# Two-layer bidirectional chunked delta-rule mixer with low-rank decays and gates

A Trainium2 kernel in Tile, and a series of changes to it. Each change is traced through the code, then its result is given.

The kernel traces Python generators (`prep_pair`, `inv`, `chain_half`, `gnorm`, `open_y`) and a main queue of projection units, and `run` interleaves them by a modelled clock kept in `E` and `rt`. A `yield` only tells `run` when to emit the generator's next instructions; reads and writes on the chip are ordered by semaphores generated from the access history of each buffer. Weights are split into high and low parts for TensorE, ScalarE does the transcendentals, VectorE most elementwise work, and GpSimd some memsets and subtractions. For each of `NP` = 8 pairs, `prep_pair` forms decays and keys for both directions `d`, `inv_half` inverts the chunk matrices in six levels, `chain_half` carries the state, and `gnorm` normalises and gates. Buffers are slots of tags, often one slot per tag, and everything runs inside `with tc.manual_schedule():`, so the emitted order decides which reader stands before which rewrite.

## The inputs

The reference program's inputs, by name, type and shape:

~~~text
x: float32 [1, 256, 2048]
c: float32 [1, 2048]
ctx: float32 [1, 256, 2048]
c_ctx: float32 [2048]
ada_w: float32 [2, 2048, 6144]
ada_b: float32 [2, 6144]
norm_g: float32 [2, 2048]
w_in: float32 [2, 2048, 10496]
tok_mu: float32 [2, 3, 1024]
decay_w0: float32 [2, 2, 1024]
decay_lora_b: float32 [2, 2, 64, 1024]
iclr_a0: float32 [2, 2, 1024]
iclr_lora_b: float32 [2, 2, 64, 1024]
key_k: float32 [2, 1024]
key_a: float32 [2, 2, 1024]
bonus_rk: float32 [2, 2, 16, 64]
gn_w: float32 [2, 1024]
gn_b: float32 [2, 1024]
vres_v0: float32 [1, 1024]
vres_lora_a: float32 [1, 2048, 32]
vres_lora_b: float32 [1, 32, 1024]
pool_w: float32 [2, 4, 256, 256]
pool_scale: float32 [2, 1024]
w_out_a: float32 [2, 1024, 2048]
w_out_b: float32 [2, 1024, 2048]
w_out: float32 [2, 2048, 2048]
final_g: float32 [2048]
~~~

## The kernel

This version passes the check below. Parts that the changes do not touch are left out, as marked.

~~~python
from contextlib import ExitStack
import concourse.bass as bass
import concourse.tile as tile
from concourse import mybir
from concourse._compat import with_exitstack
F32 = mybir.dt.float32
R32 = mybir.dt.float32r
F16 = mybir.dt.float16
U8 = mybir.dt.uint8
AF = mybir.ActivationFunctionType
ALU = mybir.AluOpType
L = 2
D = 2048
KD = D // 128
T = 512
TC = 256
NP = 8
CDEC = 0.6065306597126334
NORM_EPS = 1e-6
GN_EPS = 64 * 1e-5
SC = 1024.0
WR, WH, LA, SA = 4, 3, 5, 2
N1 = 2
AH, PACE = 400.0, 1500.0
V_MU, V_W0, V_A0, V_KK, V_KA, V_RK = 0, 24, 40, 56, 64, 80
V_GNW, V_GNB, V_PS, V_V0, V_NG, V_AB = 96, 104, 112, 120, 128, 144
NV = 192
X_OMU, X_HW0, X_HKA, X_OKA, X_HGN = 0, 24, 56, 72, 88
NX = 120
C_ID, C_BO, C_PC, C_CB, C_END = 0, 128, 256, 320, 322
M_CM, M_MM, M_END = 0, 128, 640
# ... lines 32 to 50 left out
):
    nc = tc.nc
    PS = bass.MemoryType.PSUM
    const = ctx.enter_context(tc.tile_pool(name="const", bufs=1))
    xn_p = ctx.enter_context(tc.tile_pool(name="xn", bufs=1))
    wr_p = ctx.enter_context(tc.tile_pool(name="wr", bufs=WR))
    wh_p = ctx.enter_context(tc.tile_pool(name="wh", bufs=WH))
    wl_p = ctx.enter_context(tc.tile_pool(name="wl", bufs=WH))
    ada_p = ctx.enter_context(tc.tile_pool(name="ada", bufs=1))
    dr_p = ctx.enter_context(tc.tile_pool(name="dr", bufs=1, space=bass.MemoryType.DRAM))
    pmm = ctx.enter_context(tc.tile_pool(name="pmm", bufs=2, space=PS))
    piv = ctx.enter_context(tc.tile_pool(name="piv", bufs=3, space=PS))
    pch = ctx.enter_context(tc.tile_pool(name="pch", bufs=2, space=PS))
    py = ctx.enter_context(tc.tile_pool(name="py", bufs=1, space=PS))
    d_vf = [dr_p.tile([128, T], F32, name=f"d_vf{p}") for p in range(NP)]
    d_mg = [[dr_p.tile([128, T], F32, name=f"d_mg{i}_{f}") for f in range(KD)] for i in range(2)]
    d_m1 = [dr_p.tile([128, T], F32, name=f"d_m1_{f}") for f in range(KD)]
    d_ya = [dr_p.tile([128, T], F32, name=f"d_ya{p}") for p in range(NP)]
    d_ga = [dr_p.tile([128, T], F32, name=f"d_ga{p}") for p in range(NP)]
    d_yb = [dr_p.tile([128, T], F32, name=f"d_yb{p}") for p in range(NP)]
    d_h1 = [dr_p.tile([128, TC], F32, name=f"d_h1_{f}") for f in range(KD)]
    cs_t = const.tile([128, C_END], F32, name="cs_t")
    pm_t = const.tile([128, 6, 2, 64], U8, name="pm_t")
    ve_t = const.tile([128, L, NV], F32, name="ve_t")
    fg_t = const.tile([128, KD], F32, name="fg_t")
    vx_t = const.tile([128, L, NX], F32, name="vx_t")
    id16 = const.tile([128, 64], F16, name="id16")
    smask = const.tile([128, 528], F16, name="smask")
    mm16 = const.tile([128, 512], F16, name="mm16")
    cm_r = const.tile([128, 128], R32, name="cm_r")
    bo_r = const.tile([128, 128], R32, name="bo_r")
    ones = const.tile([128, 128], F32, name="ones")
    eps_t = const.tile([128, 2], F32, name="eps_t")
    sv = const.tile([128, KD, 2], F32, name="sv")
    s_hl = const.tile([128, KD * 4 + 64], R32, name="s_hl")
    modv = const.tile([128, L, 3, KD, 2], F32, name="modv")
    n16 = const.tile([128, 8, 128], F16, name="n16")
    nlo = const.tile([128, 8, 128], F16, name="nlo")
# ... lines 89 to 91 left out
    V = lambda l, c: ve_t[:, l, c:c + 1]
    VX = lambda l, c: vx_t[:, l, c:c + 1]
    E = dict(pe=0.0, act=0.0, dve=0.0, pool=0.0, sp=0.0)
    rt = {}
    def nm(ap):
        return ap.tensor.name
    def rdy(*aps):
        return max(rt.get(nm(a), 0.0) for a in aps)
    def clk(eng, cost, o, ins, lag=60.0):
        t = E[eng]
        for a in ins:
            t = max(t, rt.get(nm(a), 0.0))
        t += cost
        E[eng] = t
        rt[nm(o)] = t + lag
    def size(ap):
        n = 1
        for s in ap.shape[1:]:
            n *= s
        return n
    def mm(out, lhsT, rhs, start=True, stop=True, dep=True):
        nc.tensor.matmul(out=out, lhsT=lhsT, rhs=rhs, start=start, stop=stop)
        n, m = size(rhs), size(lhsT)
        dt = lhsT.dtype
        if dt == F32:
            c = max(1.675 * n, 180 if m > 64 else 75)
        elif dt == R32:
            c = max(0.442 * n, 110)
        else:
            c = max(0.422 * n, 30)
        clk("pe", c, out, (lhsT, rhs) if dep else (), 180.0)
    def act(out, in_, func=AF.Copy, scale=1.0, bias=None):
        kw = {} if bias is None else dict(bias=bias)
        nc.scalar.activation(out=out, in_=in_, func=func, scale=scale, **kw)
        c = 90 + 0.84 * size(out) + 93 * ((not isinstance(scale, float)) + (bias is not None))
        if func in (AF.Sqrt, AF.Tanh, AF.Exp):
            c += 1280 * (table[0] != (func == AF.Sqrt))
            table[0] = func == AF.Sqrt
        clk("act", c, out, (in_,), 100.0)
    table = [False]
    ENG = {"dve": nc.vector, "pool": nc.gpsimd}
    def tt(out, a, b, op, eng="dve"):
        ENG[eng].tensor_tensor(out=out, in0=a, in1=b, op=op)
        clk(eng, 65 + (1.05 if eng == "dve" else 2.3) * size(out), out, (a, b), 100.0)
    def stt(out, a, s, b, op0, op1):
        nc.vector.scalar_tensor_tensor(out=out, in0=a, scalar=s, in1=b, op0=op0, op1=op1)
        clk("dve", 120 + 1.05 * size(out), out, (a, b), 100.0)
    def ts(out, a, s1, op0, s2=None, op1=None, eng="dve"):
        kw = {} if op1 is None else dict(op1=op1)
        ENG[eng].tensor_scalar(out=out, in0=a, scalar1=s1, scalar2=s2, op0=op0, **kw)
        clk(eng, 100 + (0.62 if eng == "dve" else 1.4) * size(out), out, (a,), 100.0)
    def cp(out, a, eng="dve"):
        ENG[eng].tensor_copy(out=out, in_=a)
        clk(eng, 65 + (0.8 if eng == "dve" else 3.4) * size(out), out, (a,), 100.0)
    def recip(x, n):
        for c in range(0, n, 128):
            nc.vector.reciprocal(out=x[:, c:c + 128], in_=x[:, c:c + 128])
            clk("dve", 870, x, (x,), 100.0)
    late, pend, fins = [], [], []
    def flush_fins():
        while fins:
            late.remove(fins[0])
            fins[0][1]()
    def later(t, fn):
        x = (t, fn)
        late.append(x)
        return x
    def do_late(force=False):
        i = 0
        while i < len(late):
            if force or late[i][0] <= E["pe"]:
                late.pop(i)[1]()
            else:
                i += 1
    def flush(tag=None, dram=None):
        for e in list(pend):
            if (tag is None and dram is None) or (tag and e[0] == tag) or (dram and e[1] == dram):
                late.remove(e[2])
                e[2][1]()
    def store(out, in_, tag):
        def fn():
            nc.scalar.dma_start(out=out, in_=in_)
            E["act"] = max(E["act"], rt.get(nm(in_), 0.0)) + 60
            pend.remove(e)
        e = [tag, nm(out), None]
        pend.append(e)
        e[2] = later(rdy(in_) + 200, fn)
    def load(out, in_, eng=None):
        flush(dram=nm(in_))
        (eng or nc.sync).dma_start(out=out, in_=in_)
        rt[nm(out)] = max(E["pe"], E["sp"]) + 3500
    class Pool:
        def __init__(self, name):
            self.cm = tc.tile_pool(name=name, bufs=1, reuse_waits="tile")
            self.p = self.cm.__enter__()
        def tile(self, shape, dt, tag, name, bufs=1):
            flush(tag)
            return self.p.tile(shape, dt, tag=tag, name=name, bufs=bufs)
        def close(self):
            flush()
            self.cm.__exit__(None, None, None)
    def split(raw, hi, lo):
        act(hi, raw)
        tt(lo, raw, hi, ALU.subtract)
    def setup():
        nc.sync.dma_start(out=cs_t, in_=cst[:, 0:C_END])
        with tc.tile_pool(name="sp", bufs=1) as sp:
            c_t = sp.tile([128, KD, 2], F32, name="c_t")
            nc.sync.dma_start(out=c_t, in_=cv)
            th = sp.tile([128, KD, 2], F32, name="cth")
# ... lines 202 to 209 left out
            cm = sp.tile([128, M_END], F32, name="cm")
            nc.sync.dma_start(out=cm, in_=cst[:, C_END:C_END + M_END])
            pf = sp.tile([128, 6, 2, 64], F32, name="pf")
# ... lines 213 to 232 left out
    class Unit:
        def __init__(self, chunks, steps, pre=None, post=None, need=None, raw=False, ready=None, hold=None):
            self.chunks, self.steps, self.pre, self.post, self.need = chunks, steps, pre, post, need
            for c in chunks:
                c.setdefault("raw", raw)
            self.ready, self.hold, self.tail = ready, hold, False
# ... lines 239 to 243 left out
        def pre():
            a.pre()
            b.pre()
        def post():
            a.post()
            b.post()
        return Unit([(a, b)[w].chunks[i] for _, w, i in order], steps, pre, post, a.need, False, a.ready, a.hold)
    class Main:
        def __init__(self):
            self.q1, self.q2 = [], []
            self.seq = []
            self.li = self.si = self.mi = 0
        def empty(self):
            return not (self.q1 or self.q2) and self.mi >= len(self.seq)
# ... lines 258 to 271 left out
        def ahead(self):
            while self.li < self.mi + LA:
# ... lines 274 to 276 left out
                r = wr_p.tile(list(c["src"].shape), F32, tag="wr", name="wr")
# ... lines 278 to 282 left out
            while self.si < min(self.mi + SA, self.li):
# ... lines 284 to 286 left out
                if not c["raw"]:
                    c["h"] = wh_p.tile(list(c["src"].shape), R32, tag="wh", name="whi")
                    c["l"] = wl_p.tile(list(c["src"].shape), R32, tag="wl", name="wlo")
# ... lines 290 to 319 left out
    M = Main()
    def proj(src, nk, rhs, ts_, post, ck=4, **kw):
        st = {}
        n = ts_.stop - ts_.start
        def pre():
            st["ps"] = pmm.tile([128, T], F32, tag="mm", name="ps_mm")
        def mk(k):
            def step(c):
                ps = st["ps"][:, 0:n]
                rh, rl = rhs(k)
                q = k % ck
                mm(ps, c["h"][:, q, :], rh[:, ts_], start=(k == 0), stop=False, dep=False)
                mm(ps, c["h"][:, q, :], rl[:, ts_], start=False, stop=False, dep=False)
                mm(ps, c["l"][:, q, :], rh[:, ts_], start=False, stop=(k == nk - 1), dep=False)
            return (k // ck, step)
        return Unit([dict(src=src[:, i * ck:(i + 1) * ck, :]) for i in range(nk // ck)], [mk(k) for k in range(nk)],
                    pre, lambda: post(st["ps"][:, 0:n]), **kw)
    gens = []
    pace = lambda: max(E["dve"], E["act"]) - PACE
    def run():
        while True:
            do_late()
            best, held = None, True
            for g in gens:
                while g[1] is None:
                    g[1] = next(g[0], "end")
                    if g[1] is None:
                        break
                    held = False
                if g[1] == "end" or g[1] is None:
                    continue
                if best is None or g[1] < best[1]:
                    best = g
                if g[1] <= E["pe"]:
                    best = g
                    break
            gens[:] = [g for g in gens if g[1] != "end"]
            if best is None or best[1] > E["pe"]:
                mt = M.time()
                if mt is not None and (best is None or max(mt, E["pe"]) <= best[1]):
                    M.step()
                    continue
            if best is None:
                if not gens and M.empty():
                    break
                if late:
                    do_late(True)
                elif held:
                    raise RuntimeError("stuck")
                continue
            E["pe"] = max(E["pe"], best[1])
            best[1] = next(best[0], "end")
        do_late(True)
    def ada_block(l, b, raw, after=None, pre0=None, bank=None):
        st = {}
        nr = 2 if raw else 4
        def pre():
            if pre0:
                pre0()
            pl, tg = bank or (pmm, "mm")
            st["ps"] = pl.tile([128, T], F32, tag=tg, name="ps_ada")
        def mk(k):
            def step(c):
                q = k % 2
                if raw:
                    mm(st["ps"][0:2, 0:256], sv[:, k, :], c["r"][:, q, :], start=(k == 0), stop=(k == KD - 1))
                else:
                    ps = st["ps"][0:68, 0:256]
                    s = s_hl[:, k * 4:k * 4 + 68]
                    mm(ps, s, c["h"][:, q, :], start=(k == 0), stop=False)
                    mm(ps, s, c["l"][:, q, :], start=False, stop=(k == KD - 1))
            return (k // 2, step)
        def post():
            r = ada_p.tile([4, 256], F32, tag="ar", name="ada_r")
            act(r[0:nr], st["ps"][0:nr, 0:256])
            st["r"] = r
            fins.append(later(rdy(r), fin))
# ... lines 397 to 416 left out
    def xtile(x, k, dt, name):
        return xn_p.tile([128, T], dt, tag=f"x{x}{k}", name=name)
    def norm_sum(acc, ncol):
        ps = piv.tile([128, T], F32, tag="iv", name="ps_nrm")
        mm(ps[:, 0:ncol], ones, acc)
        return ps[:, 0:ncol]
    def rstd_of(ps, rs):
        act(rs, ps, AF.Sqrt, 1.0 / D, eps_t[:, 0:1])
        recip(rs, rs.shape[-1])
    def norm_apply(l, k, rs, t, x):
        tt(t, hn[k], rs, ALU.mult)
        for s in range(2):
# ... lines 429 to 433 left out
    def phase_a(l):
# ... lines 435 to 443 left out
        cur, keep = {}, {}
        def chk(hf, j, d):
            return hf * 4 + (j if d == 0 else 3 - j)
        def shift_mix(ps, ci, p, dst, n0):
# ... lines 448 to 462 left out
        def post_lr(kind):
            def post(ps):
                S = [ap.tile([128, T], R32, tag=f"S{kind}{d}", name=f"S{kind}{d}") for d in range(2)]
                x = ap.tile([128, T], F32, tag="g0", name="lr")
                if kind == 0:
                    act(x, ps, AF.Tanh)
                else:
                    act(x, ps)
                hi = ap.tile([128, T], R32, tag="g1", name="lrh")
                lo = x.bitcast(R32)
                split(x, hi, lo)
                cp(S[0][0:64], hi[0:64])
                cp(S[0][64:128], lo[0:64])
                cp(S[1][64:128], hi[64:128])
                cp(S[1][0:64], lo[64:128])
                cur[f"S{kind}"] = S
                fl["S"] += 1
            return post
        def post_vr(ps):
            S = ap.tile([128, T], R32, tag="Sv", name="Sv")
            act(S, ps)
            for q in (32, 96):
                t = ap.tile([128, T], F32, tag="g2", name="svt")
# ... lines 486 to 489 left out
        def post_rkv(ci, p):
            def post(ps):
                n = ps.shape[-1]
                dst = ap.tile([128, T], F32, tag="rkv"[ci], name="rkv"[ci])
                shift_mix(ps, ci, p, dst[:, T - n:T], T - n)
                keep["rkv"[ci], p] = dst
                if ci == 2 and not last:
                    store(d_vf[p], dst, "v")
                fl["rkv"][p] += 1
            return post
        def gate_evac(ps, g):
            act(g, ps, AF.Tanh, 0.5)
            stt(g, g, 1.0, ps, ALU.add, ALU.mult)
        def post_ga(p):
            def post(ps):
                g = ap.tile([128, nt], F32, tag="gth", name="ga")
                gate_evac(ps, g)
                store(d_ga[p][:, 0:nt], g, "gth")
            return post
        def post_pool(g, h):
            def post(ps):
                w = (2, 4, 8, 16)[g]
                o = 8 - w // 2
                W = 272
                ns = nt // TC
                a = ap.tile([128, ns, W], F32, tag="gth", name="pp")
                b = ap.tile([128, ns, W], F32, tag=f"pool{h}", name="pooled")
                nc.vector.memset(a[:, :, 0:8], 0.0)
                nc.vector.memset(a[:, :, 264:272], 0.0)
                act(a[:, :, 8:264], ps.rearrange("p (s t) -> p s t", t=TC))
                src, step, m = a, 1, W
                while step < w:
                    m -= step
                    tt(b[:, :, 0:m], src[:, :, 0:m], src[:, :, step:step + m], ALU.add)
                    src = b
                    step *= 2
                dd = b[:, :, o:o + TC]
                for e in range(2):
                    q = o + e * (TC - 8)
                    rc = cs_t[:, C_PC + 16 * g + 8 * e:C_PC + 16 * g + 8 * e + 8]
                    tt(b[:, :, q:q + 8], b[:, :, q:q + 8], rc.unsqueeze(1).to_broadcast([128, ns, 8]), ALU.mult)
                stt(dd, dd, 1.0 / w, a[:, :, 8:264], ALU.mult, ALU.subtract)
                keep["pooled", h] = dd
            return post
        def post_gb(f):
            def post(ps):
                g = ap.tile([128, nt], F32, tag="gth", name="gb")
                gate_evac(ps, g)
                keep["gb"] = g
            return post
        def mix_unit(g, h):
            f = 2 * g + h
            st = {}
            def pre():
                st["ps"] = pmm.tile([128, T], F32, tag="mm", name="ps_mix")
            def step(c):
                for q in range(2):
                    mm(st["ps"][:, 0:nt].rearrange("p (s t) -> p s t", t=TC), c["r"][:, q, :], keep["pooled", q],
                       start=(q == 0), stop=(q == 1))
            def post():
                yb = keep["gb"]
                stt(yb, st["ps"][:, 0:nt], VX(l, X_HGN + 16 + f), yb, ALU.mult, ALU.mult)
                store(d_yb[f][:, 0:nt], yb, "gth")
            return Unit([dict(src=pool_w[l, f])], [(0, step)], pre, post, raw=True)
        def post_mg(i, f):
            def post(ps):
                th = ap.tile([128, nt], F32, tag="gth", name="mth")
                act(th, ps, AF.Tanh, 0.5)
                store(d_mg[i][f][:, 0:nt], th, "gth")
            return post
        def lora_load(p):
            lw = []
            for d in range(2):
                t = ap.tile([128, 2, 128], F32, tag="lw", name="lw", bufs=2)
# ... lines 564 to 566 left out
            if last:
                vw = ap.tile([128, 128], F32, tag="vw", name="vw")
                load(vw, vlb[p])
                vf = ap.tile([128, T], F32, tag="vf", name="vf")
# ... lines 571 to 582 left out
        def prep_pair(p, lw, vw, vf):
            r, k, v = keep.pop(("r", p)), keep.pop(("k", p)), keep.pop(("v", p))
            if last:
                vh = ap.tile([128, 128], R32, tag="vh", name="vh")
                act(vh, vw)
                tt(vh[64:128], vw[64:128], vh[64:128], ALU.subtract)
                ps = piv.tile([128, T], F32, tag="iv", name="ps_vr")
                yield rdy(vh, vf)
                mm(ps, vh, cur["Sv"])
                th = ap.tile([128, T], F32, tag="t", name="vth", bufs=2)
# ... lines 593 to 597 left out
            kk = ap.tile([128, T], F32, tag="kk", name="kk")
            act(kk, k, AF.Copy, V(l, V_KK + p))
            sq = ap.tile([128, T], F32, tag="t", name="ksq", bufs=2)
            act(sq, kk, AF.Square)
            qh = ap.tile([128, T], R32, tag="t", name="kqh", bufs=2)
            sl = ap.tile([128, T], R32, tag="ta", name="kql")
            split(sq, qh, sl)
            yield rdy(sl)
            ps = piv.tile([128, T], F32, tag="iv", name="ps_kk")
            mm(ps, bo_r, qh, stop=False)
            mm(ps, bo_r, sl, start=False)
            kn = ap.tile([128, T], F32, tag="t", name="kn", bufs=2)
            act(kn, ps, AF.Sqrt)
            def lsplit(d):
                lh = ap.tile([128, 2, 128], R32, tag="lh", name="lh")
                ll = ap.tile([128, 2, 128], R32, tag="ll", name="ll")
                split(lw[d], lh, ll)
                return lh, ll
            lhl = lsplit(0)
            yield rdy(kn) - AH
            ts(kn, kn, 1e-12, ALU.max)
            recip(kn, T)
            tt(kk, kk, kn, ALU.mult)
            AR = ap.tile([128, 2, 8, 2, 64], F32, tag="AR", name="AR", bufs=2)
            dend = ap.tile([128, 2, 8], F32, tag="dend", name="dend", bufs=2)
            bv = ap.tile([128, nt], F32, tag="bv", name="bv", bufs=2)
            BK = None
            for d in range(2):
                lh, ll = lhl
                yield rdy(lh, ll)
                x65 = ap.tile([128, 8, 65], F32, tag="x65", name="x65")
                sep = 0 if d == 0 else 64
                nc.gpsimd.memset(x65[:, :, sep:sep + 1], 0.0)
                xv = x65[:, :, 1:65] if d == 0 else x65[:, :, 0:64]
                ps = piv.tile([128, T], F32, tag="iv", name="ps_d")
                mm(ps, lh[:, 0, :], cur["S0"][d], stop=False)
                mm(ps, ll[:, 0, :], cur["S0"][d], start=False)
                act(xv, c8(ps), AF.Tanh, 0.5, VX(l, X_HW0 + d * 8 + p))
                ps2 = piv.tile([128, T], F32, tag="iv", name="ps_a")
                mm(ps2, lh[:, 1, :], cur["S1"][d], stop=False)
                mm(ps2, ll[:, 1, :], cur["S1"][d], start=False)
                ta = ap.tile([128, T], F32, tag="ta", name="ta")
                act(ta, ps2, AF.Tanh, 0.5, VX(l, X_HW0 + 16 + d * 8 + p))
                da = ap.tile([128, 8, 65], F32, tag="da", name="da")
                xf = x65.rearrange("p c t -> p (c t)")
                df = da.rearrange("p c t -> p (c t)")
                if d == 0:
                    lhl = lsplit(1)
                yield rdy(x65) - AH
                ts(xv, xv, 1.0, ALU.add)
                if d == 0:
                    nc.vector.tensor_tensor_scan(out=df, data0=smask[:, 0:520], data1=xf, initial=0.0,
                                                 op0=ALU.mult, op1=ALU.add)
                else:
                    nc.vector.tensor_tensor_scan(out=df[:, ::-1], data0=smask[:, 520:0:-1], data1=xf[:, ::-1],
                                                 initial=0.0, op0=ALU.mult, op1=ALU.add)
                clk("dve", 620, da, (x65,), 100.0)
                inc, exc = (da[:, :, 1:65], da[:, :, 0:64]) if d == 0 else (da[:, :, 0:64], da[:, :, 1:65])
                iv = xv
                b = ap.tile([128, T], F32, tag="t", name="bt", bufs=2)
                stt(b, ta, 1.0, kk, ALU.add, ALU.mult)
                yield rdy(da) - AH
                act(iv, inc, AF.Exp, 0.5 * CDEC)
                act(df, df, AF.Exp, -0.5 * CDEC)
                de = da[:, :, 64] if d == 0 else da[:, :, 0]
                dst = dend[:, d, :].rearrange("p (f j) -> p f j", f=2)
                if d == 1:
                    dst = dst[:, :, ::-1]
                yield rdy(b) - AH
                act(ta, ta, AF.Identity, VX(l, X_HKA + d * 8 + p), VX(l, X_OKA + d * 8 + p))
                cp(dst, de.rearrange("p (f j) -> p f j", f=2))
                yield rdy(da) - AH
                stt(AR[:, d, :, 0, :], c8(kk), -0.5, exc, ALU.mult, ALU.mult)
                c0 = t0 // 64
                tt(AR[:, d, c0:, 1, :], c8(r)[:, c0:], inc[:, c0:], ALU.mult)
                yield pace()
                tt(ta, ta, k, ALU.mult)
                if BK is None:
                    while p >= 1 and not fl["inv"].get((p - 1, 1)):
                        yield None
                    BK = ap.tile([128, 2, 8, 2, 64], F32, tag="BK", name="BK")
                for h in range(2):
                    hs = slice(64 * h, 64 * h + 64)
                    tt(BK[hs, d, :, h, :], c8(b[hs]), iv[hs], ALU.mult)
                yield pace()
                for h in range(2):
                    hs = slice(64 * h, 64 * h + 64)
                    tt(BK[hs, d, :, 1 - h, :], c8(ta[hs]), iv[hs], ALU.mult)
                yield pace()
                if d == 0:
                    ts(bv, ta[:, yts], V(l, V_RK + p), ALU.mult)
                else:
                    stt(bv, ta[:, yts], V(l, V_RK + 8 + p), bv, ALU.mult, ALU.add)
                yield E["pe"]
            tt(bv, bv, r[:, yts], ALU.mult)
            bh = ap.tile([128, T], R32, tag="t", name="bh", bufs=2)
            bl = ap.tile([128, nt], R32, tag="ta", name="bl")
            split(bv, bh[:, 0:nt], bl)
            keep["AR", p], keep["BK", p], keep["dend", p] = AR, BK, dend
            fl["prep"][p] = 1
            yield rdy(bl)
            ps = piv.tile([128, T], F32, tag="iv", name="ps_b")
            mm(ps[:, 0:nt], bo_r, bh[:, 0:nt], stop=False)
            mm(ps[:, 0:nt], bo_r, bl, start=False)
            yield rdy(ps) - AH
            tt(bv, ps[:, 0:nt], v[:, yts], ALU.mult)
            keep["bv", p] = bv
        def inv():
            for p in range(NP):
                for hf in range(2):
                    while not fl["prep"][p]:
                        yield None
                    idx = p * 2 + hf
                    while idx >= 2 and not fl["chain"].get(((idx - 2) // 2, idx % 2)):
                        yield None
                    yield from inv_half(p, hf)
        def inv_half(p, hf):
            AR, BK, v = keep["AR", p], keep["BK", p], keep["v", p]
            yes = not (last and hf == 0)
            w = 128 if yes else 64
            MM = ap.tile([128, 2, 4, 2, 128], F32, tag="MM", name="MM", bufs=2)
            yield rdy(BK, AR)
            for q in range(2):
                pm = [piv.tile([128, 2, 2, 128], F32, tag="iv", name="ps_M") for _ in range(2)]
# ... lines 722 to 728 left out
                for h in range(2):
                    if yes:
                        mk = mmask[:, h].rearrange("p d t -> p (d t)").unsqueeze(1).to_broadcast([128, 2, 256])
                        tt(MM[:, h, 2 * q:2 * q + 2].rearrange("p j d t -> p j (d t)"),
                           pm[h].rearrange("p j d t -> p j (d t)"), mk, ALU.mult)
                    else:
                        for d in range(2):
                            mk = mmask[:, h, d, 0:64].unsqueeze(1).to_broadcast([128, 2, 64])
                            tt(MM[:, h, 2 * q:2 * q + 2, d, 0:64], pm[h][:, :, d, 0:64], mk, ALU.mult)
                yield E["dve"] - 600
            MMv = MM.rearrange("p h j d t -> p j d h t")
            X = ap.tile([128, 8, 2, 64], F16, tag="X", name="X")
            cp(X.rearrange("p i s t -> p (i s) t"), id16.unsqueeze(1).to_broadcast([128, 16, 64]))
            n8 = n16.rearrange("p (j d) t -> p j d t", d=2)
            l8 = nlo.rearrange("p (j d) t -> p j d t", d=2)
            yield rdy(MM) - AH
            for h in range(2):
                hs = slice(64 * h, 64 * h + 64)
                act(n8[hs, :, :, 64 * h:64 * h + 64], MMv[hs, :, :, h, 0:64])
            for h in range(2):
                hs = slice(64 * h, 64 * h + 64)
                tt(l8[hs, :, :, 64 * h:64 * h + 64], MMv[hs, :, :, h, 0:64],
                   n8[hs, :, :, 64 * h:64 * h + 64], ALU.subtract, "pool")
            rn = rdy(n16)
            rl = rdy(nlo)
            sx = (0, 1)
            def upd(lev, slot, dst, src):
                el = 1 << lev
                n = dst.shape[1]
                pat = "p i (n u l) -> p i n u l"
                kw = dict(u=2, l=el)
                u = 0 if slot == 0 else 1
                m = pm_t[:, lev, slot, :].rearrange("p (n u l) -> p n u l", u=2, l=el)[:, :, u, :]
                m = m.unsqueeze(1).to_broadcast([128, n, 32 // el, el])
                nc.vector.copy_predicated(
                    dst.rearrange(pat, **kw)[:, :, :, u, :], m, src.rearrange(pat, **kw)[:, :, :, u, :])
                clk("dve", 65 + 1.05 * 32 * n, dst, (src,), 100.0)
            for lev in range(6):
                yield rn if lev == 0 else rdy(X)
                ps = piv.tile([128, 8, 64], F32, tag="iv", name="ps_Z")
                for i in range(8):
                    mm(ps[:, i, :], n16[:, i, :], X[:, i, sx[i % 2], :])
                Z = ap.tile([128, 8, 64], F16, tag="Z", name="Z", bufs=2)
                act(Z, ps, scale=1.0 / SC)
                yield rdy(Z)
                for q in range(2):
                    pw = piv.tile([128, 4, 2, 64], F32, tag="iv", name="ps_W")
                    for i4 in range(4):
                        i = 4 * q + i4
                        a = sx[i % 2]
                        for h in range(2):
                            hs = slice(64 * h, 64 * h + 64)
                            mm(pw[hs, i4, a, :], X[hs, i, 1 - a, :], Z[hs, i, :])
                            mm(pw[hs, i4, 1 - a, :], Z[hs, i, :], X[hs, i, 1 - a, :])
                    for s in range(2):
                        upd(lev, s, X[:, 4 * q:4 * q + 4, s, :], pw[:, :, s, :])
                if lev == 1:
                    yield rl - AH
                    for h in range(2):
                        hs = slice(64 * h, 64 * h + 64)
                        for d in range(2):
                            a = AR[hs, d, hf * 4:hf * 4 + 4, 0, :]
                            act(MMv[hs, :, d, h, 0:64], a if d == 0 else a[:, ::-1, :])
# ... lines 792 to 795 left out
            ps = piv.tile([128, 4, 2, 64], F32, tag="iv", name="ps_R")
            for i in range(8):
                mm(ps[:, i // 2, i % 2, :], n16[:, i, :], X[:, i, sx[i % 2], :], stop=False)
                mm(ps[:, i // 2, i % 2, :], nlo[:, i, :], X[:, i, sx[i % 2], :], start=False)
            R = ap.tile([128, 4, 2, 64], F16, tag="Z", name="R", bufs=2)
            for d in range(2):
                stt(R[:, :, d, :], Xn[:, :, d, :], -SC, ps[:, :, d, :], ALU.mult, ALU.add)
            yield rdy(R)
            ps = piv.tile([128, 4, 2, 64], F32, tag="iv", name="ps_X")
# ... lines 805 to 808 left out
            X1 = ap.tile([128, 4, 2, 64], F32, tag="X1", name="X1", bufs=2)
            stt(X1, Xt, 2 * SC, ps, ALU.mult, ALU.add)
            ps = piv.tile([128, 4, 64], F32, tag="iv", name="ps_V")
# ... lines 812 to 815 left out
            VT = ap.tile([128, 4, 64], F32, tag="VT", name="VT", bufs=2)
# ... lines 817 to 821 left out
            BKt = ap.tile([128, 4, 2, 128], F32, tag="BKt", name="BKt")
            for q in range(2):
                ps = piv.tile([128, 2, 2, 128], F32, tag="iv", name="ps_T")
# ... lines 825 to 843 left out
        def chain_half(p, hf, st):
# ... lines 845 to 847 left out
            def vparts(j):
                PV = ap.tile([128, 2, 2, 64], F32, tag="PV", name="PV", bufs=2)
                SV = ap.tile([128, 2, 2, 64], F32, tag="SV", name="SV", bufs=2)
# ... lines 851 to 857 left out
            for j in range(4):
                jj = hf * 4 + j
                fin = jj == 7
                PV, SV = nxt
                if st["P"] is None:
                    P = ap.tile([128, 2, 64], F32, tag="P", name="P", bufs=2)
                    nc.gpsimd.memset(P, 0.0)
                    st["P"] = P
                P = st["P"]
# ... lines 867 to 873 left out
                pz = pch.tile([128, 2, 64], F32, tag="ch", name="ps_z")
# ... lines 875 to 878 left out
                Zs = ap.tile([128, 2, 64], F32, tag="Zs", name="Zs", bufs=2)
                act(Zs, pz)
                yield rdy(Zs, X1)
                pa = pch.tile([128, 2, 64], F32, tag="ch", name="ps_a")
# ... lines 883 to 889 left out
                if not fin:
                    pp = pch.tile([128, 2, 64], F32, tag="ch", name="ps_p")
# ... lines 892 to 895 left out
                    Pn = ap.tile([128, 2, 64], F32, tag="P", name="P", bufs=2)
# ... lines 897 to 899 left out
                if yes:
                    if "Y" not in st:
                        st["Y"] = py.tile([128, T], F32, tag="y", name="ps_y")
                    Y = st["Y"]
# ... lines 904 to 916 left out
        def gnorm():
            for p in range(NP):
                while ("Y", p) not in keep:
                    yield None
                Y = keep.pop(("Y", p))[:, 0:nt]
                yield rdy(Y)
                yh = ap.tile([128, nt], R32, tag="g0", name="yh")
                yl = ap.tile([128, nt], R32, tag="g1", name="yl")
# ... lines 925 to 927 left out
                pc = piv.tile([128, T], F32, tag="iv", name="ps_c")
                mm(pc[:, 0:nt], cm_r, yh, stop=False)
                mm(pc[:, 0:nt], cm_r, yl, start=False)
                yc = ap.tile([128, nt], F32, tag="g2", name="yc")
                act(yc, pc[:, 0:nt])
                sq = ap.tile([128, nt], F32, tag="g0", name="gsq")
                act(sq, yc, AF.Square)
                qh = ap.tile([128, nt], R32, tag="g1", name="gqh")
                sl = ap.tile([128, nt], R32, tag="g3", name="gql")
                split(sq, qh, sl)
                yield rdy(sl, qh)
                pv = piv.tile([128, T], F32, tag="iv", name="ps_v")
                mm(pv[:, 0:nt], bo_r, qh, stop=False)
                mm(pv[:, 0:nt], bo_r, sl, start=False)
                ga = ap.tile([128, nt], F32, tag="g3", name="gal")
                load(ga, d_ga[p][:, 0:nt])
                rs = ap.tile([128, nt], F32, tag="g1", name="grs")
                act(rs, pv[:, 0:nt], AF.Sqrt, 1.0 / 64, eps_t[:, 1:2])
                yield rdy(rs) - AH
                recip(rs, nt)
                tt(yc, yc, rs, ALU.mult)
                yield rdy(yc) - AH
                act(yc, yc, AF.Identity, VX(l, X_HGN + p), VX(l, X_HGN + 8 + p))
                while ("bv", p) not in keep:
                    yield None
                bv = keep.pop(("bv", p))
                yield rdy(yc) - AH
                stt(yc, bv, 0.5, yc, ALU.mult, ALU.add)
                tt(yc, yc, ga, ALU.mult)
                yield rdy(yc) - AH
                if "yl" in keep:
                    parts("l", p, yc)
                else:
                    store(d_ya[p][:, 0:nt], yc, "g2")
                    keep["spilled"] = p + 1
                for x in ("AR", "BK", "dend", "v"):
                    keep.pop((x, p))
                keep["gn_done"] = p + 1
        def parts(x, p, y):
            h, lo = (xtile(x, p + 8 * i, R32, "y" + x)[:, 0:nt] for i in range(2))
            split(y, h, lo)
            keep["y" + x][p] = (h, lo)
        def open_y():
            while not (M.mi < len(M.seq) and M.seq[M.mi]["u"].tail):
                yield None
            n = keep.get("spilled", 0)
            keep["yh"], keep["yl"] = [None] * NP, [None] * NP
            todo = [("h", d_yb, p) for p in range(NP)] + [("l", d_ya, p) for p in range(n)]
            ys = []
            for i in range(len(todo) + 1):
                if i < len(todo):
                    y = ap.tile([128, nt], F32, tag=f"pool{i % 2}", name="ldp")
# ... lines 980 to 984 left out
            keep["open"] = True
        def load_g(f):
            if f < KD:
                g = ap.tile([128, nt], F32, tag=f"pool{f % 2}", name="th1")
                load(g, d_mg[1][f][:, 0:nt])
                keep["g1", f] = g
        def post_b(f):
            def post(ps):
                load_g(f + 1)
                m = ap.tile([128, nt], F32, tag="gth", name="m1")
                stt(m, keep.pop(("g1", f)), 1.0, ps, ALU.add, ALU.mult)
                store(d_m1[f][:, 0:nt], m, "gth")
            return post
        def start_group(hook=None):
# ... lines 999 to 1007 left out
            for k in range(KD):
                def mk(i, k=k):
                    def step(c):
                        if not pss:
                            pss.extend(pl.tile([128, T], F32, tag=tg, name="ps_st") for pl, tg in pools)
                        for j in range(3):
                            f = 3 * i + j
                            tsl = defs[f][0]
                            ps = pss[f][:, 0:tsl.stop - tsl.start]
                            w = slice(j * 128, (j + 1) * 128)
                            mm(ps, c["h"][:, w], xh[k][:, tsl], start=(k == 0), stop=False)
                            mm(ps, c["h"][:, w], xl[k][:, tsl], start=False, stop=False)
                            mm(ps, c["l"][:, w], xh[k][:, tsl], start=False, stop=(k == KD - 1))
                    return (i, step)
# ... lines 1022 to 1025 left out
                    def post():
                        for (tsl, po), ps in zip(defs, pss):
                            po(ps[:, 0:tsl.stop - tsl.start])
# ... lines 1029 to 1041 left out
        def fillers(ada):
# ... lines 1043 to 1051 left out
            for f in range(KD):
                for i in (1, 0):
                    u = proj(win(50 + 16 * i + f), KD, rhs, yts, post_mg(i, f))
                    q.append(zipped(u, ada.pop(0)) if i and ada else u)
            return q
        def tail(ada):
            free = lambda: not M.q1
            for u in ada:
                u.hold, u.tail = free, True
            q = list(ada)
            for f in range(KD):
                u = proj(w_b[l, f], NP, lambda k: keep["yh"][k], slice(0, nt), post_b(f), hold=free,
                         ready=lambda: "open" in keep)
                u.tail = True
                if f == 0:
                    pre0 = u.pre
                    def pre():
                        load_g(0)
                        pre0()
# ... lines 1071 to 1074 left out
    def phase_b(l, A, hsrc, extra):
# ... lines 1076 to 1081 left out
        def ldg(f):
            if f < KD:
                g = B["p"].tile([128, nt], F32, tag="g0", name="th0", bufs=3)
                m = B["p"].tile([128, nt], F32, tag="m1", name="m1", bufs=3)
# ... lines 1086 to 1088 left out
        def post_a(f):
            def post(ps):
                ldg(f + 2)
                g, m1 = keep.pop(("g", f))
                m = B["p"].tile([128, nt], F32, tag="m0", name="m0", bufs=2)
                stt(m, g, 1.0, ps, ALU.add, ALU.mult)
                tt(m, m, m1, ALU.add)
                split(m, B["h"][:, f, :], B["l"][:, f, :])
            return post
        def ldh(f):
            if f < KD:
                h = B["p"].tile([128, nt], F32, tag="hl", name="hl", bufs=3)
                load(h, hsrc(f))
                hq[f] = h
        def post_o(f):
            def post(ps):
                ldh(f + 2)
                h = hq.pop(f)
                o = hn[f] = xtile("l", f, F32, "hn")[:, ts_]
                for s in range(2 - nt // TC, 2):
                    c = slice(s * TC - t0, s * TC - t0 + TC)
                    stt(o[:, c], ps[:, c], modv[:, l, 2, f, s:s + 1], h[:, c], ALU.mult, ALU.add)
                sq = B["p"].tile([128, nt], F32, tag="sq", name="sq", bufs=2)
                act(sq, o, AF.Square)
                if f == 0:
                    cp(B["acc"], sq)
                else:
                    tt(B["acc"], B["acc"], sq, ALU.add)
                if last:
                    act(o, o, AF.Copy, fg_t[:, f:f + 1])
                else:
                    store(d_h1[f], o[:, TC:T], f"xl{f}")
            return post
        q = []
        for f in range(KD):
            u = proj(w_a[l, f], NP, lambda k: yl()[k], ts_, post_a(f))
            if f == 0:
                def pre(pre0=u.pre):
                    A()["ap"].close()
                    B["p"] = Pool(f"b{l}")
                    for x in "hl":
                        B[x] = B["p"].tile([128, KD, nt], R32, tag="mg" + x, name="mg" + x)
                    B["acc"] = B["p"].tile([128, nt], F32, tag="acc", name="acc")
# ... lines 1132 to 1140 left out
                def pre(pre0=u.pre):
                    ldh(0)
                    ldh(1)
                    pre0()
# ... lines 1145 to 1148 left out
    with tc.manual_schedule():
        setup()
        A = [phase_a(0), None]
        ap = A[0]["ap"]
        acc = ap.tile([128, T], F32, tag="ta", name="acc")
        rs = ap.tile([128, T], F32, tag="g3", name="rs")
        def norm0():
            for k in range(KD):
                sq = ap.tile([128, T], F32, tag="t", name="sq", bufs=2)
# ... lines 1158 to 1162 left out
        def after0(b):
            for k in range(b + 1) if b == 3 else [b] if b > 3 else []:
                norm_apply(0, k, rs, ap.tile([128, T], F32, tag="t", name="nt", bufs=2),
                           ap.tile([128, T], F32, tag="kk", name="nx"))
# ... lines 1167 to 1181 left out
        def to_1():
# ... lines 1183 to 1185 left out
            a["rs"] = a["ap"].tile([128, T], F32, tag="g3", name="rs")
# ... lines 1187 to 1193 left out
        def hook1(k):
            ap = A[1]["ap"]
            for i in (0, 1) if k == 0 else (k + 1,) if k + 1 < KD else ():
                norm_apply(1, i, A[1]["rs"], ap.tile([128, T], F32, tag="t", name="nt", bufs=2),
                           ap.tile([128, T], F32, tag="kk", name="nx"))
# ... lines 1199 to 1201 left out
        rs = B1["p"].tile([128, TC], F32, tag="rs", name="rs")
# ... lines 1203 to 1207 left out
def _layout(x, c, ctx, c_ctx, ada_w, ada_b, norm_g, w_in, tok_mu, decay_w0, decay_lora_b, iclr_a0,
# ... lines 1209 to 1230 left out
    va = np.tile(vres_lora_a[0], (1, 4))
# ... lines 1232 to 1235 left out
    vb = np.tile(vres_lora_b[0], (4, 1))
# ... lines 1237 to 1282 left out
_ORDER = ["hT", "cv", "ada_w", "w_in", "w_st", "w_a", "w_b", "w_o", "lora", "vlb", "pool_w", "vec", "cst",
          "pmask"]
def kernel(**inputs):
# ... lines 1286 to 1291 left out
    for n in _ORDER:
        feed[f"in_{n}"] = arrays[n]
        args.append(nc.dram_tensor(f"in_{n}", arrays[n].shape, mybir.dt.from_np(arrays[n].dtype),
                                   kind="ExternalInput").ap())
    o = nc.dram_tensor("out_0", (KD, 128, TC), F32, kind="ExternalOutput").ap()
# ... lines 1297 to 1302 left out
~~~

## The check

Each version is built for the chip and then run in the instruction-level simulator with its race detector on. The run must end, and the outputs must be finite and agree with the reference within bounds. A version can fail by a data race (a PSUM bank conflict among them), a semaphore race, a deadlock, NaN or inf, wrong values, a read of memory that it has not written, or a refusal by the build. The simulator fills memory that was never written with NaN and refuses most reads of bytes that still belong to an earlier tile. Tile gives a tile its slot at its first write; tiles of one tag take their slots in the order in which the code first writes them, while other ready work may be reordered; a deadlock over slots is found when the kernel is built.

## Change 1, to the kernel above

~~~diff
--- before.py
+++ after.py
@@ -623,7 +623,9 @@
             bv = ap.tile([128, nt], F32, tag="bv", name="bv", bufs=2)
             BK = None
             for d in range(2):
-                lh, ll = lhl
+                lh = ap.tile([128, 2, 128], R32, tag="lh", name="lh")
+                ll = ap.tile([128, 2, 128], R32, tag="ll", name="ll")
+                split(lw[d], lh, ll)
                 yield rdy(lh, ll)
                 x65 = ap.tile([128, 8, 65], F32, tag="x65", name="x65")
                 sep = 0 if d == 0 else 64
@@ -633,6 +635,7 @@
                 mm(ps, lh[:, 0, :], cur["S0"][d], stop=False)
                 mm(ps, ll[:, 0, :], cur["S0"][d], start=False)
                 act(xv, c8(ps), AF.Tanh, 0.5, VX(l, X_HW0 + d * 8 + p))
+                ts(xv, xv, 1.0, ALU.add, eng="pool")
                 ps2 = piv.tile([128, T], F32, tag="iv", name="ps_a")
                 mm(ps2, lh[:, 1, :], cur["S1"][d], stop=False)
                 mm(ps2, ll[:, 1, :], cur["S1"][d], start=False)
~~~

The change splits `lw[d]` into fresh `lh` and `ll` tiles at the top of each pass, leaving the `lsplit` calls in place, and adds a `pool` `ts` adding 1.0 to `xv` after its Tanh. Two things are to be checked: whether every `lh` and `ll` tile has its last reader issued before its slot is rewritten, and whether `xv` reaches the scan with 1.0 added exactly once.

`lsplit(0)` writes one `lh` and one `ll`, each of a tag with one buffer, and that `lh` is read only by the subtraction inside `split`. The pass `d = 0` then writes its own pair from `lw[0]` and issues four matmuls on it, two into `ps` and two into `ps2`. `lsplit(1)` stands below those four, and the split at the top of `d = 1` stands below `lsplit(1)`. All four pairs are rewritten only after their last reader has been issued, and each pass multiplies with its own `lw[d]`.

The Tanh writes `xv`, and `ts(xv, xv, 1.0, ALU.add, eng="pool")` adds 1.0. The old line `ts(xv, xv, 1.0, ALU.add)` still stands after `yield rdy(x65) - AH` and adds 1.0 again before the scan.

The scan therefore sums 2 + tanh where 1 + tanh is meant. At scale `-0.5 * CDEC` the extra 1 becomes a factor exp(-0.303), about 0.74, per step and exp(-19.4) over the 64 steps that reach `dend`. Every access is ordered and the numbers stay finite, but the decays are wrong.

Verdict: it gives wrong values.

Result: the version gave wrong values.

~~~text
output 0 (1, 256, 2048): relative error 5.934e-01 (under 2e-2 is asked for); farthest at (0, 55, 116): -128.86172485351562 for 73.13347625732422
~~~

## Change 2, to the kernel above

~~~diff
--- before.py
+++ after.py
@@ -633,6 +633,7 @@
                 mm(ps, lh[:, 0, :], cur["S0"][d], stop=False)
                 mm(ps, ll[:, 0, :], cur["S0"][d], start=False)
                 act(xv, c8(ps), AF.Tanh, 0.5, VX(l, X_HW0 + d * 8 + p))
+                ts(xv, xv, 1.0, ALU.add, eng="pool")
                 ps2 = piv.tile([128, T], F32, tag="iv", name="ps_a")
                 mm(ps2, lh[:, 1, :], cur["S1"][d], stop=False)
                 mm(ps2, ll[:, 1, :], cur["S1"][d], start=False)
@@ -641,10 +642,7 @@
                 da = ap.tile([128, 8, 65], F32, tag="da", name="da")
                 xf = x65.rearrange("p c t -> p (c t)")
                 df = da.rearrange("p c t -> p (c t)")
-                if d == 0:
-                    lhl = lsplit(1)
-                yield rdy(x65) - AH
-                ts(xv, xv, 1.0, ALU.add)
+                yield rdy(ta)
                 if d == 0:
                     nc.vector.tensor_tensor_scan(out=df, data0=smask[:, 0:520], data1=xf, initial=0.0,
                                                  op0=ALU.mult, op1=ALU.add)
~~~

The change moves the addition of 1.0 to `xv` onto `pool` right after the Tanh, removes the `lsplit(1)` call, and makes the yield before the scan wait on `ta`. Two things are to be checked: whether the scan reads `x65` only after the `pool` addition has written `xv`, and whether `lh` and `ll` hold the split of `lw[1]` in the second pass.

`ts(xv, xv, 1.0, ALU.add, eng="pool")` writes a view of `x65`, and the scan takes `data1=xf`, another view of the same tile. The scan is emitted later, so the access history gives it a read-after-write wait on the GpSimd addition. `yield rdy(ta)` only sets the time at which `run` resumes the generator. The VectorE `ts` is gone, so 1.0 is added exactly once before the scan.

`lhl` is assigned by `lhl = lsplit(0)` before the loop, and the deleted `lhl = lsplit(1)` was its only other assignment. Both passes begin with `lh, ll = lhl`. In the pass `d = 1` the four matmuls therefore multiply `cur["S0"][1]` and `cur["S1"][1]`, built from rows 64 to 127 of the low-rank output, by the split of `lw[0]`.

No slot is reused too early, since no further `lh` is written between the passes. The fault is in the data: the second direction's `x65` and `ta` come from the first direction's weights, and through `da`, `AR` and `BK` they reach the output as wrong values.

Verdict: it gives wrong values.

Result: the version gave wrong values.

~~~text
output 0 (1, 256, 2048): relative error 1.033e+00 (under 2e-2 is asked for); farthest at (0, 127, 224): -101.0581283569336 for 149.7600860595703
~~~

## Change 3, to the kernel above

~~~diff
--- before.py
+++ after.py
@@ -982,7 +982,6 @@
                 if i:
                     yield rdy(ys[i - 1])
                     parts(todo[i - 1][0], todo[i - 1][2], ys[i - 1])
-            keep["open"] = True
         def load_g(f):
             if f < KD:
                 g = ap.tile([128, nt], F32, tag=f"pool{f % 2}", name="th1")
@@ -1061,7 +1060,7 @@
             q = list(ada)
             for f in range(KD):
                 u = proj(w_b[l, f], NP, lambda k: keep["yh"][k], slice(0, nt), post_b(f), hold=free,
-                         ready=lambda: "open" in keep)
+                         ready=lambda: "yh" in keep and all(keep["yh"]))
                 u.tail = True
                 if f == 0:
                     pre0 = u.pre
~~~

The change drops the `"open"` flag and lets the `w_b` units become ready once every entry of `keep["yh"]` is filled. Two things are to be checked: whether each `ldp` tile under the `pool0` and `pool1` tags is read by `parts` before `load_g` needs its slot, and whether every `keep["yl"]` entry is filled before `phase_b` uses it.

`todo` lists eight `d_yb` entries, then the spilled `d_ya` pairs, and entry i loads an `ldp` under `pool{i % 2}`, one slot per tag. `keep["yh"]` is full once `parts` has handled entry 7, while the spilled entries are still outstanding. Whenever `open_y` waits on a load, `run` may call `M.step()`, and the first `w_b` unit is now ready: its `pre` calls `load_g(0)`, which writes a `th1` under `pool0`.

That `th1` takes the slot after an even spilled entry, say entry 8, and keeps it until the `stt` of `post_b(0)`, which follows the unit's 8 × 3 = 24 matmuls. Between those steps `run` resumes `open_y`, which reaches the next even entry, then entry 10, again `pool0`. Its load waits for `th1` to be released; the release waits for the `stt`; and the `stt` is likely emitted behind VectorE work that needs that load, such as the subtraction in `parts`, an order that `tc.manual_schedule()` keeps on VectorE. One slot is needed for two live tiles, so the circle is closed.

The new test ignores `keep["yl"]`, but the first `w_a` unit of `phase_b` has its own test, `u.ready = lambda: yl() and all(yl())`, so every entry of `keep["yl"]` is filled before `phase_b` uses it.

Verdict: it deadlocks.

Result: the version deadlocked.

~~~text
DeadlockException: Deadlock detected!
Tile ldp_18452 (needed by I-18453, InstDMACopy from kernel.py::181) is waiting for a slot of tag 'pool0' of pool 'a0' (bufs=1); all of that tag's slots are held by th1_18434.
If the tiles on a line above must be live at the same time, raise bufs= for their tag or give some of them another tag.
  line 1296, in kernel: with tile.TileContext(nc) as tc:
~~~

## Change 4, to the kernel above

~~~diff
--- before.py
+++ after.py
@@ -750,7 +750,11 @@
                 tt(l8[hs, :, :, 64 * h:64 * h + 64], MMv[hs, :, :, h, 0:64],
                    n8[hs, :, :, 64 * h:64 * h + 64], ALU.subtract, "pool")
             rn = rdy(n16)
-            rl = rdy(nlo)
+            for h in range(2):
+                hs = slice(64 * h, 64 * h + 64)
+                for d in range(2):
+                    a = AR[hs, d, hf * 4:hf * 4 + 4, 0, :]
+                    act(MMv[hs, :, d, h, 0:64], a if d == 0 else a[:, ::-1, :])
             sx = (0, 1)
             def upd(lev, slot, dst, src):
                 el = 1 << lev
@@ -782,13 +786,6 @@
                             mm(pw[hs, i4, 1 - a, :], Z[hs, i, :], X[hs, i, 1 - a, :])
                     for s in range(2):
                         upd(lev, s, X[:, 4 * q:4 * q + 4, s, :], pw[:, :, s, :])
-                if lev == 1:
-                    yield rl - AH
-                    for h in range(2):
-                        hs = slice(64 * h, 64 * h + 64)
-                        for d in range(2):
-                            a = AR[hs, d, hf * 4:hf * 4 + 4, 0, :]
-                            act(MMv[hs, :, d, h, 0:64], a if d == 0 else a[:, ::-1, :])
             yield rdy(X)
             X4 = X.rearrange("p (j d) s t -> p j (d s) t", d=2)
             Xn = X4[:, :, 0::3, :]
~~~

The change moves the `act` copies of `AR` into `MMv` from after level 1 of the loop to just after `nlo` is computed, and removes `rl` with its yield. Two things are to be checked: whether the `pool` subtraction into `l8` has read `MMv` before those copies overwrite it, and whether no later step still needs the former contents of `MMv`.

The `"pool"` subtraction reads `MMv[hs, :, :, h, 0:64]`, 64 partitions by 4 × 2 blocks by 64 columns for each `h`. The four moved `act` calls write the same elements, one `(h, d)` each, and stand below both subtractions. The access history of `MM` gives each copy a write-after-read wait on the GpSimd instruction that read its block. The `n8` conversions also read these elements and are emitted before the copies as well. The deleted `yield rl - AH` was a time for `run` and ordered nothing on the chip.

Between the new place and the old one stand levels 0 and 1. They read `n16`, `X`, `Z` and `pm_t`, and `MM` occurs in none of their lines. The residual matmuls into `ps_R` read `n16` and `nlo`, which hold their own copies of the former contents.

The source is ready too: `inv` waits for `fl["prep"][p]`, which `prep_pair` sets after its last write to `AR`. The copies therefore put the same values into `MM`, only earlier.

Verdict: it passes the check.

Result: the version passed the check.

## Change 5, on top of change 4

~~~diff
--- before.py
+++ after.py
@@ -21,7 +21,6 @@
 SC = 1024.0
 WR, WH, LA, SA = 4, 3, 5, 2
 N1 = 2
-AH, PACE = 400.0, 1500.0
 V_MU, V_W0, V_A0, V_KK, V_KA, V_RK = 0, 24, 40, 56, 64, 80
 V_GNW, V_GNB, V_PS, V_V0, V_NG, V_AB = 96, 104, 112, 120, 128, 144
 NV = 192
@@ -335,7 +334,6 @@
         return Unit([dict(src=src[:, i * ck:(i + 1) * ck, :]) for i in range(nk // ck)], [mk(k) for k in range(nk)],
                     pre, lambda: post(st["ps"][:, 0:n]), **kw)
     gens = []
-    pace = lambda: max(E["dve"], E["act"]) - PACE
     def run():
         while True:
             do_late()
@@ -608,13 +606,6 @@
             mm(ps, bo_r, sl, start=False)
             kn = ap.tile([128, T], F32, tag="t", name="kn", bufs=2)
             act(kn, ps, AF.Sqrt)
-            def lsplit(d):
-                lh = ap.tile([128, 2, 128], R32, tag="lh", name="lh")
-                ll = ap.tile([128, 2, 128], R32, tag="ll", name="ll")
-                split(lw[d], lh, ll)
-                return lh, ll
-            lhl = lsplit(0)
-            yield rdy(kn) - AH
             ts(kn, kn, 1e-12, ALU.max)
             recip(kn, T)
             tt(kk, kk, kn, ALU.mult)
@@ -623,7 +614,9 @@
             bv = ap.tile([128, nt], F32, tag="bv", name="bv", bufs=2)
             BK = None
             for d in range(2):
-                lh, ll = lhl
+                lh = ap.tile([128, 2, 128], R32, tag="lh", name="lh")
+                ll = ap.tile([128, 2, 128], R32, tag="ll", name="ll")
+                split(lw[d], lh, ll)
                 yield rdy(lh, ll)
                 x65 = ap.tile([128, 8, 65], F32, tag="x65", name="x65")
                 sep = 0 if d == 0 else 64
@@ -633,6 +626,7 @@
                 mm(ps, lh[:, 0, :], cur["S0"][d], stop=False)
                 mm(ps, ll[:, 0, :], cur["S0"][d], start=False)
                 act(xv, c8(ps), AF.Tanh, 0.5, VX(l, X_HW0 + d * 8 + p))
+                ts(xv, xv, 1.0, ALU.add, eng="pool")
                 ps2 = piv.tile([128, T], F32, tag="iv", name="ps_a")
                 mm(ps2, lh[:, 1, :], cur["S1"][d], stop=False)
                 mm(ps2, ll[:, 1, :], cur["S1"][d], start=False)
@@ -641,10 +635,7 @@
                 da = ap.tile([128, 8, 65], F32, tag="da", name="da")
                 xf = x65.rearrange("p c t -> p (c t)")
                 df = da.rearrange("p c t -> p (c t)")
-                if d == 0:
-                    lhl = lsplit(1)
-                yield rdy(x65) - AH
-                ts(xv, xv, 1.0, ALU.add)
+                yield rdy(ta)
                 if d == 0:
                     nc.vector.tensor_tensor_scan(out=df, data0=smask[:, 0:520], data1=xf, initial=0.0,
                                                  op0=ALU.mult, op1=ALU.add)
@@ -654,23 +645,20 @@
                 clk("dve", 620, da, (x65,), 100.0)
                 inc, exc = (da[:, :, 1:65], da[:, :, 0:64]) if d == 0 else (da[:, :, 0:64], da[:, :, 1:65])
                 iv = xv
-                b = ap.tile([128, T], F32, tag="t", name="bt", bufs=2)
-                stt(b, ta, 1.0, kk, ALU.add, ALU.mult)
-                yield rdy(da) - AH
                 act(iv, inc, AF.Exp, 0.5 * CDEC)
                 act(df, df, AF.Exp, -0.5 * CDEC)
                 de = da[:, :, 64] if d == 0 else da[:, :, 0]
                 dst = dend[:, d, :].rearrange("p (f j) -> p f j", f=2)
                 if d == 1:
                     dst = dst[:, :, ::-1]
-                yield rdy(b) - AH
+                b = ap.tile([128, T], F32, tag="t", name="bt", bufs=2)
+                stt(b, ta, 1.0, kk, ALU.add, ALU.mult)
                 act(ta, ta, AF.Identity, VX(l, X_HKA + d * 8 + p), VX(l, X_OKA + d * 8 + p))
                 cp(dst, de.rearrange("p (f j) -> p f j", f=2))
-                yield rdy(da) - AH
+                yield rdy(da)
                 stt(AR[:, d, :, 0, :], c8(kk), -0.5, exc, ALU.mult, ALU.mult)
                 c0 = t0 // 64
                 tt(AR[:, d, c0:, 1, :], c8(r)[:, c0:], inc[:, c0:], ALU.mult)
-                yield pace()
                 tt(ta, ta, k, ALU.mult)
                 if BK is None:
                     while p >= 1 and not fl["inv"].get((p - 1, 1)):
@@ -679,11 +667,9 @@
                 for h in range(2):
                     hs = slice(64 * h, 64 * h + 64)
                     tt(BK[hs, d, :, h, :], c8(b[hs]), iv[hs], ALU.mult)
-                yield pace()
                 for h in range(2):
                     hs = slice(64 * h, 64 * h + 64)
                     tt(BK[hs, d, :, 1 - h, :], c8(ta[hs]), iv[hs], ALU.mult)
-                yield pace()
                 if d == 0:
                     ts(bv, ta[:, yts], V(l, V_RK + p), ALU.mult)
                 else:
@@ -699,7 +685,6 @@
             ps = piv.tile([128, T], F32, tag="iv", name="ps_b")
             mm(ps[:, 0:nt], bo_r, bh[:, 0:nt], stop=False)
             mm(ps[:, 0:nt], bo_r, bl, start=False)
-            yield rdy(ps) - AH
             tt(bv, ps[:, 0:nt], v[:, yts], ALU.mult)
             keep["bv", p] = bv
         def inv():
@@ -741,7 +726,6 @@
             cp(X.rearrange("p i s t -> p (i s) t"), id16.unsqueeze(1).to_broadcast([128, 16, 64]))
             n8 = n16.rearrange("p (j d) t -> p j d t", d=2)
             l8 = nlo.rearrange("p (j d) t -> p j d t", d=2)
-            yield rdy(MM) - AH
             for h in range(2):
                 hs = slice(64 * h, 64 * h + 64)
                 act(n8[hs, :, :, 64 * h:64 * h + 64], MMv[hs, :, :, h, 0:64])
@@ -940,18 +924,12 @@
                 load(ga, d_ga[p][:, 0:nt])
                 rs = ap.tile([128, nt], F32, tag="g1", name="grs")
                 act(rs, pv[:, 0:nt], AF.Sqrt, 1.0 / 64, eps_t[:, 1:2])
-                yield rdy(rs) - AH
                 recip(rs, nt)
                 tt(yc, yc, rs, ALU.mult)
-                yield rdy(yc) - AH
                 act(yc, yc, AF.Identity, VX(l, X_HGN + p), VX(l, X_HGN + 8 + p))
-                while ("bv", p) not in keep:
-                    yield None
                 bv = keep.pop(("bv", p))
-                yield rdy(yc) - AH
                 stt(yc, bv, 0.5, yc, ALU.mult, ALU.add)
                 tt(yc, yc, ga, ALU.mult)
-                yield rdy(yc) - AH
                 if "yl" in keep:
                     parts("l", p, yc)
                 else:
~~~

The change removes `AH`, `pace` and many yields, including `gnorm`'s wait for `bv`, splits `lw[d]` inside the loop, moves the `xv` addition to `pool`, and computes `b` later. Two things are to be checked: whether `("bv", p)` is in `keep` whenever `gnorm` pops it, and whether `lh` and `ll` hold the split of `lw[d]` through the matmuls of each pass.

`prep_pair` sets `fl["prep"][p] = 1`, pauses once at `yield rdy(bl)`, and then emits the matmuls, the `tt` and `keep["bv", p] = bv` without a further pause. `gnorm` pops after `("Y", p)`, which `chain_half` builds with `X1`, and `inv_half` makes `X1` only after six levels. `bl` was written on VectorE before the flag, and `clk` only moves `E["dve"]` forward, so every `rdy(X)` of those levels is later than `rdy(bl)`. Each `rdy(X)` also lies past `E["pe"]` when yielded, so across those levels `run` turns to the generator waiting on `bl`. `bv` is in `keep` long before the pop.

Each pass writes `lh` and `ll` from `lw[d]` and issues its four matmuls on them. The rewrite for `d = 1` stands at the top of the next pass, below all four, so the single slot of each tag is freed by readers already emitted.

The pool `ts` is now the only addition to `xv`, and the scan has a read-after-write wait on it. `b` is formed from `ta` above the Identity that overwrites `ta`.

Verdict: it passes the check.

Result: the version passed the check.

## Change 6, to the kernel above

~~~diff
--- before.py
+++ after.py
@@ -943,18 +943,12 @@
                 load(ga, d_ga[p][:, 0:nt])
                 rs = ap.tile([128, nt], F32, tag="g1", name="grs")
                 act(rs, pv[:, 0:nt], AF.Sqrt, 1.0 / 64, eps_t[:, 1:2])
-                yield rdy(rs) - AH
                 recip(rs, nt)
                 tt(yc, yc, rs, ALU.mult)
-                yield rdy(yc) - AH
                 act(yc, yc, AF.Identity, VX(l, X_HGN + p), VX(l, X_HGN + 8 + p))
-                while ("bv", p) not in keep:
-                    yield None
                 bv = keep.pop(("bv", p))
-                yield rdy(yc) - AH
                 stt(yc, bv, 0.5, yc, ALU.mult, ALU.add)
                 tt(yc, yc, ga, ALU.mult)
-                yield rdy(yc) - AH
                 if "yl" in keep:
                     parts("l", p, yc)
                 else:
@@ -982,7 +976,6 @@
                 if i:
                     yield rdy(ys[i - 1])
                     parts(todo[i - 1][0], todo[i - 1][2], ys[i - 1])
-            keep["open"] = True
         def load_g(f):
             if f < KD:
                 g = ap.tile([128, nt], F32, tag=f"pool{f % 2}", name="th1")
@@ -1061,7 +1054,7 @@
             q = list(ada)
             for f in range(KD):
                 u = proj(w_b[l, f], NP, lambda k: keep["yh"][k], slice(0, nt), post_b(f), hold=free,
-                         ready=lambda: "open" in keep)
+                         ready=lambda: "yh" in keep and all(keep["yh"]))
                 u.tail = True
                 if f == 0:
                     pre0 = u.pre
~~~

The change removes several yields and the wait for `bv` from `gnorm`, and replaces the `"open"` flag with a test that all `keep["yh"]` entries are filled. Two things are to be checked: whether `load_g` claims a `pool0` or `pool1` slot only after `parts` has been issued on the `ldp` tile there, and whether `("bv", p)` is in `keep` whenever `gnorm` pops it.

`load_g(f)` writes a `th1` under `pool{f % 2}`, and `open_y` writes its `ldp` tiles under the same two tags, each with `bufs=1`. The `"open"` flag came after the last `parts`; the new test is met after entry 7, the last of the eight `d_yb`. The spilled `d_ya` entries from index 8 on then share `run` with the first `w_b` unit. Its `pre` calls `load_g(0)`, and that `th1` follows an even spilled entry, say entry 8, into `pool0`.

Its reader is the `stt` in `post_b(0)`, emitted after 24 matmuls. Before that, `open_y` emits the load of the next even entry, then entry 10, also `pool0`. The load waits for the one slot, the slot for the `stt`, and the `stt` likely stands behind VectorE work that needs that load, such as the subtraction in `parts`, in the order that `tc.manual_schedule()` keeps on VectorE. Nothing can move.

The pop of `("bv", p)` holds. After `fl["prep"][p] = 1`, `prep_pair` pauses at `rdy(bl)` and `rdy(ps) - AH`, while `("Y", p)` needs `X1`, made after six levels of `inv_half` whose `rdy(X)` times are later than `rdy(bl)`; the second time lies before `E["pe"]` when yielded, since `rdy(ps)` is 180 past it and `AH` is 400. The slot circle alone stops the build.

Verdict: it deadlocks.

Result: the version deadlocked.

~~~text
DeadlockException: Deadlock detected!
Tile ldp_18452 (needed by I-18453, InstDMACopy from kernel.py::181) is waiting for a slot of tag 'pool0' of pool 'a0' (bufs=1); all of that tag's slots are held by th1_18434.
If the tiles on a line above must be live at the same time, raise bufs= for their tag or give some of them another tag.
  line 1290, in kernel: with tile.TileContext(nc) as tc:
~~~

## Change 7, to the kernel above

~~~diff
--- before.py
+++ after.py
@@ -663,14 +663,14 @@
                 dst = dend[:, d, :].rearrange("p (f j) -> p f j", f=2)
                 if d == 1:
                     dst = dst[:, :, ::-1]
-                yield rdy(b) - AH
+                b = ap.tile([128, T], F32, tag="t", name="bt", bufs=2)
+                stt(b, ta, 1.0, kk, ALU.add, ALU.mult)
                 act(ta, ta, AF.Identity, VX(l, X_HKA + d * 8 + p), VX(l, X_OKA + d * 8 + p))
                 cp(dst, de.rearrange("p (f j) -> p f j", f=2))
-                yield rdy(da) - AH
+                yield rdy(da)
                 stt(AR[:, d, :, 0, :], c8(kk), -0.5, exc, ALU.mult, ALU.mult)
                 c0 = t0 // 64
                 tt(AR[:, d, c0:, 1, :], c8(r)[:, c0:], inc[:, c0:], ALU.mult)
-                yield pace()
                 tt(ta, ta, k, ALU.mult)
                 if BK is None:
                     while p >= 1 and not fl["inv"].get((p - 1, 1)):
@@ -679,11 +679,9 @@
                 for h in range(2):
                     hs = slice(64 * h, 64 * h + 64)
                     tt(BK[hs, d, :, h, :], c8(b[hs]), iv[hs], ALU.mult)
-                yield pace()
                 for h in range(2):
                     hs = slice(64 * h, 64 * h + 64)
                     tt(BK[hs, d, :, 1 - h, :], c8(ta[hs]), iv[hs], ALU.mult)
-                yield pace()
                 if d == 0:
                     ts(bv, ta[:, yts], V(l, V_RK + p), ALU.mult)
                 else:
@@ -699,7 +697,6 @@
             ps = piv.tile([128, T], F32, tag="iv", name="ps_b")
             mm(ps[:, 0:nt], bo_r, bh[:, 0:nt], stop=False)
             mm(ps[:, 0:nt], bo_r, bl, start=False)
-            yield rdy(ps) - AH
             tt(bv, ps[:, 0:nt], v[:, yts], ALU.mult)
             keep["bv", p] = bv
         def inv():
~~~

The change allocates and computes a further `b` tile just before the Identity `act` on `ta`, keeping the earlier one, and removes or alters several yields in `prep_pair`. Two things are to be checked: whether the `b` that feeds `BK` is computed from `ta` before Identity overwrites it, and whether the two slots of tag `t` accommodate the extra tile without waiting on a later-issued reader.

`ta` receives its Tanh, and the first `stt(b, ta, 1.0, kk, ALU.add, ALU.mult)` reads it. The new `stt` has the same operands and stands directly above `act(ta, ta, AF.Identity, ...)`. Nothing between the two writes `ta` or `kk`, so both `b` tiles hold the same product. The Identity on ScalarE gets a write-after-read wait on the VectorE reads, and the name `b` that feeds `BK` is the second tile.

Tag `t` has two slots, and from `ksq` on one pair writes `ksq`, `kqh`, `kn`, two `bt` per pass and `bh`. `kqh` is last read by a matmul above `kn`, and `kn` by `tt(kk, kk, kn, ALU.mult)` above the loop. The first `bt` of a pass has no reader, and the second is read by two `BK` products of its own pass. Whenever a tile needs a slot, one has all its accessors already emitted.

The deleted yields were times for `run`. The wait on `fl["inv"]` before `BK` is kept, and `ps_b` is now read right after its matmuls.

Verdict: it passes the check.

Result: the version passed the check.
